# A change to a kernel

A Trainium2 kernel in raw Bass. Each change is traced through the code before it is run; then its result is given, and at the end why.

## The inputs

From the reference program:

~~~python
D_MODEL = 1024
BATCH = 1
SEQ = 128
DEPTH = 2
DEC_BATCH = 1
DEC_SEQ = 128
PAST_LEN = 128
GRID_W = 64
N_EVEN = (DEPTH + 1) // 2
N_ODD = DEPTH // 2
POOL_WINDOWS = (2, 4, 8, 16)
POOL_GROUPS = 4
POOL_GROUP_DIM = D_MODEL // 8
POOL_DIM = POOL_GROUPS * POOL_GROUP_DIM
HEAD_DIM = 64
N_Q_HEADS = (D_MODEL // 2) // HEAD_DIM
N_KV_HEADS = 2
Q_PER_KV = N_Q_HEADS // N_KV_HEADS
Q_DIM = N_Q_HEADS * HEAD_DIM
KV_DIM = N_KV_HEADS * HEAD_DIM
ATTN_WINDOW = 128
ATTN_BLOCK = 128
ATTN_SCALE = HEAD_DIM ** -0.5
ROPE_BASE = 10000.0
ROPE_AXIS_DIM = HEAD_DIM // 2
IN_AB = POOL_DIM + Q_DIM + 2 * KV_DIM
MIX_AB = POOL_DIM + Q_DIM
CONV_DIM = D_MODEL
CONV_WIDTH = 31
N_GROUPS = 4
EXPERTS_PER_GROUP = 4
N_EXPERTS = N_GROUPS * EXPERTS_PER_GROUP
TOP_K_IN_GROUP = 2
EXPERT_HIDDEN = D_MODEL // 2
EPS = 1e-6
NEG_BIG = -1e30
kernel_name = "hybrid_pool_swa_conformer_hmoe_dit_step"
~~~

The reference program's inputs, by name, type and shape:

~~~text
x_prompt: float32 [1, 128, 1024]
x_sample: float32 [1, 128, 1024]
cache_k: float32 [1, 1, 128, 2, 64]
cache_v: float32 [1, 1, 128, 2, 64]
c: float32 [1, 1024]
c_ctx: float32 [1024]
w_ada: float32 [2, 1024, 6144]
b_ada: float32 [2, 6144]
norm_mix_g: float32 [2, 1024]
norm_ffn_g: float32 [2, 1024]
w_in_ab: float32 [1, 1024, 1280]
pool_w: float32 [1, 4, 128, 128]
pool_scale: float32 [1, 512]
attn_sink: float32 [1, 8]
w_out_ab: float32 [1, 1024, 1024]
conv_w1: float32 [1, 1024, 2048]
conv_b1: float32 [1, 2048]
conv_dw: float32 [1, 31, 1024]
conv_dw_b: float32 [1, 1024]
conv_ln_g: float32 [1, 1024]
conv_ln_b: float32 [1, 1024]
conv_w2: float32 [1, 1024, 1024]
conv_b2: float32 [1, 1024]
router_grp: float32 [2, 1024, 4]
router_exp: float32 [2, 4, 1024, 4]
moe_w1: float32 [2, 16, 1024, 512]
moe_w3: float32 [2, 16, 1024, 512]
moe_w2: float32 [2, 16, 512, 1024]
final_g: float32 [1024]
~~~

## The kernel

This version passes the check below. Parts that the changes do not touch are left out, as marked.

~~~python
from contextlib import ExitStack
import numpy as np
import concourse.bass as bass
from concourse import mybir
P = 128
ALU = mybir.AluOpType
ACT = mybir.ActivationFunctionType
F32 = mybir.dt.float32
AX = mybir.AxisListType
D = 1024
DC = D // P
TG = 128
NT = 2 * TG
# ... lines 14 to 17 left out
FC = FF // P
EPS = 1e-6
SCALE = HD ** -0.5
TAPS = 31
HALF = TAPS // 2
UL = TG + 2 * HALF
# ... lines 24 to 32 stand in the diff
LIMIT = CAP + 0.5
TW = 512
C_ID, C_ROT, C_COS, C_SIN, C_CNT, C_SEL, C_IOTA, C_UPPER = 0, 128, 256, 384, 512, 1024, 1026, 1090
C_W = 1218
# ... lines 37 to 51 stand in the diff
             w_in_ab, pool_w, pool_scale, attn_sink, w_out_ab, conv_w1, conv_b1, conv_dw, conv_dw_b,
             conv_ln_g, conv_ln_b, conv_w2, conv_b2, router_grp, router_exp, moe_w1, moe_w3, moe_w2,
             final_g, shape_consts, y_prompt, y_sample, state_k, state_v):
    with ExitStack() as ctx:
# ... lines 56 to 59 left out
        ps = ctx.enter_context(nc.psum_tensor("ps", [P, 8, 512], F32))
        psx = ps[:, 0:4, :].rearrange("p b (h t) -> p (b h) t", h=2)
        ps_part = ps[:, 7, :]
        ps_ada = ps[:, 6, 384:480].rearrange("p (m g) -> p m g", g=2)
        ps_norm = ps[:, 5, 0:NT]
        ps_rank = ps[:, 5, NT + 64:NT + 112].rearrange("p (s e) -> p s e", s=3)
        ps_logit = ps[:, 5, NT:NT + 64].rearrange("p (g j) -> p g j", g=2)
        ring = sb("ring", [P, SLOTS, DC * TW])
        cst = sb("cst", [P, C_W])
        ones = sb("ones", [P, P])
        zrow = sb("zrow", [1, 512])
        xtok = sb("xtok", [P, 2, D])
        diag = xtok[:, :, :].rearrange("p g d -> p (g d)").rearrange("p (n q) -> p n q", q=P)
        xT = sb("xT", [P, DC, NT])
        hT = sb("hT", [P, DC, NT])
        sq = sb("sq", [P, DC, NT])
        vec = sb("vec", [P, V_ROWS])
        bias = sb("bias", [P, 2, 48])
        dw = sb("dw", [P, DC, TAPS])
# ... lines 79 to 81 left out
        csil = sb("csil", [P, DC, 32])
        part = sb("part", [P, 2, TW])
# ... lines 84 to 109 left out
        work = sb("work", [P, 6144])
# ... lines 111 to 116 left out
        upad = work[:, 0:DC * 2 * UL].rearrange("p (c g t) -> p c g t", c=DC, g=2)
        conv = work[:, 2560:2560 + DC * NT].rearrange("p (c t) -> p c t", c=DC)
# ... lines 119 to 133 left out
        rg = sb("rg", [P, 12, 2, 4])
        rs = sb("rs", [P, 12, 2])
# ... lines 136 to 144 left out
        sel = cst[:, C_SEL:C_SEL + 2]
# ... lines 146 to 149 left out
        tiles_used = sem("tiles_used")
# ... lines 151 to 163 left out
        part_ready = sem("part_ready")
        mod_done = sem("mod_done")
        diag_ready = sem("diag_ready")
        diag_used = sem("diag_used")
        dconv_done = sem("dconv_done")
        dconv_ready = sem("dconv_ready")
        mod_taken = sem("mod_taken")
# ... lines 171 to 196 left out
        glu_done = sem("glu_done")
        sig_ready = sem("sig_ready")
        u_ready = sem("u_ready")
        tap_done = sem("tap_done")
# ... lines 201 to 211 left out
        gexp_in = sem("gexp_in")
        gexp_out = sem("gexp_out")
# ... lines 214 to 244 left out
        def wtile(key):
            w = ring[:, TILE[key] % SLOTS, :]
            return w.rearrange("p (k n) -> p k n", k=FC if key[0] == "w2" else DC)
        def landed(eng, key):
            n = TILE[key]
            eng.wait_ge(slot_full[n % SLOTS], 16 * (n // SLOTS + 1))
        def used(eng, key):
            eng.wait_ge(tiles_used, TILE[key] + 1)
# ... lines 253 to 257 left out
        SOURCE = {
# ... lines 259 to 261 left out
            "cw1": lambda l, n: conv_w1[0, :, n * TW:(n + 1) * TW],
            "cw2": lambda l, n: conv_w2[0, :, n * TW:(n + 1) * TW],
# ... lines 264 to 267 left out
        def _(sp):
            def load(key):
                n = TILE[key]
                src = SOURCE[key[0]](key[1], key[2])
                width = src.shape[1]
                dst = ring[:, n % SLOTS, 0:DC * width].rearrange("p (k n) -> p k n", k=DC)
                if n >= SLOTS:
                    sp.wait_ge(tiles_used, n - SLOTS + 1)
                sp.dma_start(dst, src.rearrange("(k p) n -> p k n", p=P)).then_inc(slot_full[n % SLOTS], 16)
            for g, x in enumerate((x_prompt, x_sample)):
                sp.dma_start(xtok[:, g, :], x[0]).then_inc(s_x, 16)
            sp.wait_ge(small_issued, 2)
            for key in STREAM[:TILE["w1", 0, 0]]:
                load(key)
            def load_experts(l):
                first = TILE["w1", l, 0]
                with sp.Fori(0, PAIRS) as i:
                    for j, w in enumerate((moe_w1, moe_w3, moe_w2)):
                        for u in range(2):
# ... lines 287 to 289 left out
                            src = w[l, bass.ds(i * 2 + u, 1)].rearrange("o (k p) n -> p (o k) n", p=P)
                            sp.wait_ge(tiles_used, i * 6 + (n - SLOTS + 1))
                            sp.dma_start(dst, src).then_inc(slot_full[n % SLOTS], 16)
            load_experts(0)
            for key in STREAM[TILE["w2", 0, NE - 1] + 1:TILE["w1", 1, 0]]:
                load(key)
            load_experts(1)
            for g, y in enumerate((y_prompt, y_sample)):
                sp.wait_ge(out_ready[g], 2)
                sp.dma_start(y[0], xtok[:, g, :]).then_inc(s_out, 16)
            sp.wait_ge(s_out, 64)
        @block.tensor
# ... lines 302 to 327 stand in the diff
                    last = mm(dst, ones[:, :], src[:, k, :], k == 0, k == DC - 1)
                last.then_inc(done, 1)
            def norm_sums(n):
                column_sums(ps_norm, sq, sq_ready[n], lambda k: k + 1, ss_done[n])
# ... lines 332 to 343 left out
            for k in range(DC):
                nc.tensor.transpose(ps[:, 5, k * TAPS:(k + 1) * TAPS], rows_dw[:, k * P:(k + 1) * P],
                                    ident[0:TAPS, 0:TAPS])
# ... lines 347 to 349 left out
            pe.wait_ge(s_fill, 2)
            mm(ps[:, 4, 256:256 + NH], ones[0:1, :],
               sinkrow[0:1, :].rearrange("o (i r) -> o r i", r=2)).then_inc(s_vt, 1)
# ... lines 353 to 359 stand in the diff
                for m in range(4):
                    for k in range(DC):
                        if ready is not None and m == 0:
                            pe.wait_ge(ready, k + 1)
                        last = mm(out(m), w[:, k, m * P:(m + 1) * P], hT[:, k, :], k == 0, k == DC - 1)
                last.then_inc(tiles_used, 1)
            project(("in", 0, 0), lambda m: psx[:, m, :], h_ready[0])
            project(("in", 0, 1), lambda m: psx[:, 4 + m, :])
            landed(pe, LAST_IN)
            w = ring[:, TILE[LAST_IN] % SLOTS, 0:DC * 2 * P].rearrange("p (k n) -> p k n", k=DC)
            for k in range(DC):
                mm(ps[:, 4, 0:NT], w[:, k, 0:P], hT[:, k, :], k == 0, k == DC - 1)
            for k in range(DC):
                mm(ps[:, 5, 0:2 * P], hT[:, k, 0:TG], w[:, k, 0:2 * P], k == 0, k == DC - 1)
            for k in range(DC):
                last = mm(ps[:, 4, NT:NT + P], hT[:, k, TG:NT], w[:, k, P:2 * P], k == 0, k == DC - 1)
# ... lines 376 to 382 stand in the diff
            pe.wait_ge(a_ready, 1)
            pe.wait_ge(kv_ready, 1)
            pe.wait_ge(qk_ready, 2)
            for r in range(2):
                lo, hi = 64 * r, 64 * r + 64
                for i in range(4):
                    kv = (2 * i + r) // 4
                    mm(ps[:, r, i * P:(i + 1) * P], qT[lo:hi, i, 0:TG], kT[lo:hi, int(kv != r), 0:TG])
            nc_last = None
            for r in range(2):
                lo, hi = 64 * r, 64 * r + 64
                for i in range(4):
                    kv = (2 * i + r) // 4
                    at = (i % 2) * 2 * P
                    b = 2 + 2 * r + i // 2
                    mm(ps[:, b, at:at + P], qT[lo:hi, i, TG:NT], kT[lo:hi, int(kv != r), TG:NT])
# ... lines 399 to 405 stand in the diff
                last = nc.tensor.transpose(ps[:, n // 4, (n % 4) * P:(n % 4 + 1) * P], probs[:, n, :], ident)
                if n % 4 == 3:
                    last.then_inc(pt_done, 1)
            pe.wait_ge(pt_ready, 6)
            for r in range(2):
                for i in range(4):
# ... lines 412 to 414 left out
                    mm(psx[64 * r:64 * r + 64, i, 0:TG], kvctx[:, P + 64 * kv:P + 64 * kv + 64], probsT[:, h, :])
                    mm(psx[64 * r:64 * r + 64, i, TG:NT], vlat[:, v], probsT[:, 8 + 2 * h, :], True, False)
                    last = mm(psx[64 * r:64 * r + 64, i, TG:NT], cvtok[:, v], probsT[:, 9 + 2 * h, :], False, True)
            last.then_inc(pv_done, 1)
            pe.wait_ge(pooled_ready, 1)
            for m in range(4):
                last = mm(psx[:, 4 + m, :], poolw[:, m, :], apad[:, m, :, APAD:APAD + TG])
            last.then_inc(pool_done, 1)
            pe.wait_ge(mix_ready, 2)
            for n in range(2):
                key = ("out", 0, n)
                landed(pe, key)
                w = wtile(key)
                for m in range(4):
                    for k in range(DC):
                        last = mm(psx[:, 4 * n + m, :], w[:, k, m * P:(m + 1) * P], mixT[:, k, :],
                                  k == 0, k == DC - 1)
                    if m == 1:
                        last.then_inc(y_done[0], 1)
                last.then_inc(tiles_used, 1)
            norm_sums(1)
# ... lines 436 to 443 stand in the diff
                for g in range(2):
                    for k in range(DC):
                        last = nc.tensor.transpose(ps[:, 2 * g + k // 4, (k % 4) * P:(k % 4 + 1) * P],
# ... lines 447 to 452 stand in the diff
                mm(ps_rank[:, 1, :], ones[:, :], mask[:, 0, :], False, True)
                mm(ps_rank[:, 2, :], ones[:, :], mask[:, 0, :], True, False)
                mm(ps_rank[:, 2, :], ones[:, :], mask[:, 1, :], False, True).then_inc(rank_done, 1)
                pe.wait_ge(htok_ready, 4 * l + 4)
                for b in range(4):
                    mm(ps[:, b, :], zrow[0:1, 0:P], zrow[0:1, :])
# ... lines 459 to 463 left out
                with pe.Fori(0, PAIRS) as i:
# ... lines 465 to 467 left out
                    dense = pe.value_load(overflow[0:1, bass.ds(i, 1)], min_val=0, max_val=1)
                    with pe.If(dense == 0):
# ... lines 470 to 473 left out
                        for k in range(DC):
                            for g in range(2):
                                last = mm(ps[:, 4 + k // 4, (k % 4) * P:(k % 4 + 1) * P],
# ... lines 477 to 479 left out
                        for w, bank, j in ((w1, 6, 0), (w3, 7, 2)):
# ... lines 481 to 486 left out
                            for k in range(DC):
                                if j == 0 and k == 4:
                                    pe.wait_ge(hsel_hi, n + 1)
                                for u in range(2):
                                    c = slice(CAP * u, CAP * u + CAP)
                                    last = mm(ps[c, bank, :], hsel[:, k, c], w[u][:, k, :], k == 0, k == DC - 1)
                            last.then_inc(tiles_used, 2)
# ... lines 494 to 502 left out
                        for h in range(2):
                            for f in range(FC):
                                if h == 0 and f % 2 == 0:
                                    pe.wait_ge((hidT_lo, hidT_hi)[f // 2], n + 1)
                                for u in range(2):
                                    c = slice(CAP * u, CAP * u + CAP)
                                    last = mm(ps[c, 4 + h, :], hidT[:, f, c], w2[u][:, f, h * 512:(h + 1) * 512],
# ... lines 510 to 512 left out
                        last.then_inc(tiles_used, 2)
                        pe.wait_ge(ysel_lo, n + 1)
                        for m in range(DC):
# ... lines 516 to 519 left out
                            last = mm(psx[:, m, :], ysel[:, m * P:(m + 1) * P], spread, False, True)
                        last.then_inc(pair_done, 1)
                    with pe.Else():
                        pe.wait_ge(gdiag_ready, n + 1)
                        mm(ps[:, 4, :], ones[:, :], gate_diag).then_inc(gatebc_done, 1)
                        pe.wait_ge(gatebc_ready, n + 1)
                        for u in range(2):
                            tile_landed(u)
                            tile_landed(2 + u)
                            for m in range(FC):
                                for w, at in ((w1[u], 0), (w3[u], NT)):
                                    for k in range(DC):
                                        last = mm(ps[:, 4 + m, at:at + NT], w[:, k, m * P:(m + 1) * P],
# ... lines 533 to 535 left out
                            for f in range(FC):
                                pe.wait_ge(dense_act_ready, n * 2 * FC + (FC * u + f + 1))
                                for m in range(DC):
                                    last = mm(psx[:, m, :], w2[u][:, f, m * P:(m + 1) * P], dense_act[:, f, :],
                                              False, True)
                                    if f == m == 0:
                                        last.then_inc(tiles_used, 1 + 2 * u)
                        last.then_inc(pair_done, 1)
                        pe.sem_inc(spread_done, 1)
                        pe.sem_inc(gather_done, 2)
                        pe.sem_inc(turn_done, 2)
                        pe.sem_inc(ysel_done, 1)
# ... lines 548 to 554 stand in the diff
                    key = ("cw1", 1, h + j)
                    landed(pe, key)
                    w = wtile(key)
                    for m in range(4):
                        b = (4 * h + m) % 6
                        if half == 0 and 4 * h + m >= 6:
                            pe.wait_ge(u_ready, 4 * h + m - 5)
                        for k in range(DC):
                            if h == 0 and half == 0 and m == 0:
                                pe.wait_ge(h_ready[2], k + 1)
                            last = mm(ps[:, b, half * NT:(half + 1) * NT], w[:, k, m * P:(m + 1) * P],
                                      hT[:, k, :], k == 0, k == DC - 1)
# ... lines 567 to 583 stand in the diff
            column_sums(ps[:, 4, 0:NT], sq, csq_ready, lambda k: k + 1, var_done)
            for n in range(2):
                key = ("cw2", 1, n)
                landed(pe, key)
                w = wtile(key)
                for m in range(4):
                    for k in range(DC):
                        if n == 0 and m == 0:
                            pe.wait_ge(cs_ready, k + 1)
                        last = mm(psx[:, 4 * n + m, :], w[:, k, m * P:(m + 1) * P], hT[:, k, :],
# ... lines 594 to 596 left out
                last.then_inc(tiles_used, 1)
            norm_sums(3)
            moe(1, 3)
# ... lines 600 to 607 left out
        def _(act):
# ... lines 609 to 628 left out
            nc.scalar.activation(csil[:, :, 0:2].rearrange("p k g -> p g k"), vec[:, V_CCTX:V_CCTX + 2 * DC].rearrange("p (g k) -> p g k", g=2),
                                 ACT.Silu).then_inc(s_csil, 1)
            def norm_act(n, shift, meanwhile=None):
                for k in range(DC):
                    act.wait_ge(x_ready[n], k + 1)
                    nc.scalar.activation(sq[:, k, :], xT[:, k, :], ACT.Square).then_inc(sq_ready[n], 1)
                act.wait_ge(ss_done[n], 1)
                nc.scalar.activation(root[:, :], ps_norm, ACT.Sqrt, bias=eps[:, 0:1],
                                     scale=1.0 / D).then_inc(root_ready[n], 1)
                if meanwhile is not None:
                    meanwhile()
                if shift is None:
                    return
                for k in range(DC):
                    act.wait_ge(hpre_ready[n], k + 1)
                    for g in range(2):
                        last = nc.scalar.activation(hT[:, k, g * TG:(g + 1) * TG], hT[:, k, g * TG:(g + 1) * TG],
                                                    ACT.Identity, bias=mod[:, shift[0], shift[1] + k, g:g + 1])
                    last.then_inc(h_ready[n], 1)
            def take_part(keys):
                for key in keys:
                    n = ADA[key]
                    used(act, key)
                    if n >= 2:
# ... lines 653 to 659 stand in the diff
                                 psx[:, 0:4, :].rearrange("p c (g t) -> p c g t", g=2), ACT.Copy).then_inc(a_ready, 1)
            act.wait_ge(qkv_done, 1)
            nc.scalar.activation(kvctx[:, :], ps[:, 5, 0:2 * P], ACT.Copy).then_inc(kv_ready, 1)
# ... lines 663 to 669 stand in the diff
                                     bias=nmax[:, 0, h:h + 1], scale=SCALE,
                                     accum_out=rsum[:, 0, h:h + 1]).then_inc(exp_ready, 1)
            for h in range(NH):
                nc.scalar.activation(probs[:, 8 + 2 * h:10 + 2 * h, :],
                                     ps[:, 2 + h // 2, (h % 2) * NT:(h % 2 + 1) * NT].rearrange(
                                         "p (s k) -> p s k", s=2), ACT.Exp,
                                     bias=nmax[:, 1, h:h + 1], scale=SCALE,
# ... lines 677 to 683 stand in the diff
            act.wait_ge(pv_done, 1)
# ... lines 685 to 697 stand in the diff
                    n = i + l * PAIRS
                    dense = act.value_load(overflow[0:1, bass.ds(i, 1)], min_val=0, max_val=1)
                    with act.If(dense == 0):
                        act.wait_ge(gather_done, n * 2 + 1)
                        nc.scalar.activation(hsel[:, 0:4, :], ps[:, 4, :].rearrange("p (k j) -> p k j", k=4),
                                             ACT.Copy).then_inc(hsel_lo, 1)
                        act.wait_ge(tiles_used, i * 6 + (first + 2))
                        nc.scalar.activation(sil, ps[:, 6, :], ACT.Silu).then_inc(sil_ready, 1)
                        act.wait_ge(turn_done, n * 2 + 1)
                        nc.scalar.activation(hidT[:, 0:2, :], ps[:, 6, 0:2 * P].rearrange("p (f j) -> p f j", f=2),
                                             ACT.Copy).then_inc(hidT_lo, 1)
                        act.wait_ge(ysel_done, n + 1)
                        nc.scalar.activation(ysel[:, 0:512], ps[:, 4, :], ACT.Copy).then_inc(ysel_lo, 1)
                        act.sem_inc(dense_sil_ready, 2 * FC)
                    with act.Else():
# ... lines 713 to 718 left out
                                                     ACT.Silu).then_inc(dense_sil_ready, 1)
                        act.sem_inc(hsel_lo, 1)
                        act.sem_inc(sil_ready, 1)
# ... lines 722 to 739 stand in the diff
                            act.wait_ge(dconv_done, before // (TAPS + 1) + 1)
                        else:
# ... lines 742 to 751 stand in the diff
                act.wait_ge(cent_ready, k + 1)
                nc.scalar.activation(sq[:, k, :], conv[:, k, :], ACT.Square).then_inc(csq_ready, 1)
            act.wait_ge(var_done, 1)
            nc.scalar.activation(root[:, :], ps[:, 4, 0:NT], ACT.Sqrt, bias=eps[:, 0:1],
                                 scale=1.0 / D).then_inc(croot_ready, 1)
            for k in range(DC):
                act.wait_ge(cn_ready, k + 1)
                nc.scalar.activation(hT[:, k, :], conv[:, k, :], ACT.Silu, bias=vec[:, V_LNB + k:V_LNB + k + 1],
                                     scale=vec[:, V_LNG + k:V_LNG + k + 1]).then_inc(cs_ready, 1)
            for k in range(DC):
                product(act, y_done[2], "cw2", 1, k)
                nc.scalar.activation(sq[:, k, :], psx[:, k, :], ACT.Identity,
                                     bias=vec[:, V_CB2 + k:V_CB2 + k + 1]).then_inc(yb_ready, 1)
            norm_act(3, (1, 24))
            moe_act(1)
            norm_act(4, None)
            for g in range(2):
                act.wait_ge(out_t, g + 1)
                nc.scalar.activation(xtok[:, g, 0:512], ps[:, 2 * g, :], ACT.Copy).then_inc(out_ready[g], 1)
        @block.gpsimd
        def _(pool):
# ... lines 773 to 775 left out
            vrow(V_CB1, conv_b1[0])
# ... lines 777 to 786 left out
            nc.gpsimd.memset(csil[:, :, :], 0.0).then_inc(s_fill, 1)
            nc.gpsimd.memset(ones[:, :], 1.0)
# ... lines 789 to 795 left out
            for n in range(4):
# ... lines 797 to 799 left out
                nc.gpsimd.tensor_tensor(dst[:, n:4, :, 0:length], src[:, n:4, :, 0:length],
                                        src[:, n:4, :, step:step + length], ALU.add).then_inc(s_pool, 1)
                pool.wait_ge(s_pool, 3 * n + 1)
                lo = APAD - WINDOWS[n] // 2
                nc.gpsimd.tensor_tensor(mean4[:, :, :], dst[:, n, :, lo:lo + TG],
                                        icnt[:, n:n + 1, :].to_broadcast([P, 2, TG]), ALU.mult).then_inc(s_pool, 1)
# ... lines 806 to 812 left out
        def _(dve):
# ... lines 814 to 819 left out
            def take_mod(l, p0, p1):
                dve.wait_ge(mod_done, ADA["ada", l, 2 * p1 - 1] + 1)
                a, b = 8 * p0, 8 * p1
                link(V.tensor_tensor(mod[:, l, a:b, :], ps_ada[:, a:b, :],
                                     bias[:, l, a:b].unsqueeze(2).to_broadcast([P, b - a, 2]), ALU.add))
                for which, p, v in ((0, 1, V_NMIX), (1, 4, V_NFFN)):
                    if p0 <= p < p1:
                        g = vec[:, v + DC * l:v + DC * (l + 1)].unsqueeze(2).to_broadcast([P, DC, 2])
                        link(V.scalar_tensor_tensor(out=gain[:, l, which], in0=mod[:, l, 8 * p:8 * p + 8, :],
                                                    scalar=1.0, in1=g, op0=ALU.add, op1=ALU.mult))
                dve.sem_inc(mod_taken, 1)
# ... lines 831 to 852 left out
            V.tensor_copy(vec[:, :], ps[:, 4, 0:V_ROWS]).then_inc(s_vec, 1)
# ... lines 854 to 864 left out
            take_mod(0, 0, 2)
# ... lines 866 to 876 left out
            V.tensor_tensor(rt[:, 0:4, :], qT[:, :, TG:NT], cos.unsqueeze(1).to_broadcast([P, 4, TG]), ALU.mult)
            link(V.tensor_tensor(rt[:, 4, :], kT[:, 0, TG:NT], cos, ALU.mult))
            dve.wait_ge(rot_done, 1)
            V.tensor_tensor(rt2[:, 0:4, :], ps[:, 2, :].rearrange("p (c t) -> p c t", c=4),
                            sin.unsqueeze(1).to_broadcast([P, 4, TG]), ALU.mult)
            link(V.tensor_tensor(rt2[:, 4, :], ps[:, 4, 0:P], sin, ALU.mult))
            V.tensor_tensor(qT[:, :, TG:NT], rt[:, 0:4, :], rt2[:, 0:4, :], ALU.add).then_inc(qk_ready, 1)
            link(V.tensor_tensor(kT[:, 0, TG:NT], rt[:, 4, :], rt2[:, 4, :], ALU.add))
            V.tensor_copy(kT[0:64, 1, TG:NT], kT[64:128, 0, TG:NT])
            V.tensor_copy(kT[64:128, 1, TG:NT], kT[0:64, 0, TG:NT]).then_inc(qk_ready, 1)
            take_mod(0, 2, 4)
# ... lines 888 to 890 left out
            link(V.scalar_tensor_tensor(out=nmax[:, :, :], in0=smax[:, :, :], scalar=SCALE,
                                        in1=sink[:, :].unsqueeze(1).to_broadcast([P, 2, NH]),
                                        op0=ALU.mult, op1=ALU.max))
            V.tensor_scalar(nmax[:, :, :], nmax[:, :, :], -1.0, None, ALU.mult).then_inc(nmax_ready, 1)
            dve.wait_ge(nmax_ready, 1)
            V.tensor_tensor(esink[:, :, :], nmax[:, :, :], sink[:, :].unsqueeze(1).to_broadcast([P, 2, NH]),
                            ALU.add).then_inc(nmax_ready, 1)
            dve.wait_ge(exp_ready, 17)
            link(V.tensor_tensor(rden[:, :, :], rsum[:, :, :], esink[:, :, :], ALU.add))
            link(V.reciprocal(rden[:, :, :], rden[:, :, :]))
            for h in range(NH):
                last = V.tensor_scalar(probs[:, h, :], probs[:, h, :], rden[:, 0, h:h + 1], None, ALU.mult)
            last.then_inc(probs_ready, 1)
            for h in range(NH):
                last = V.tensor_scalar(probs[:, 8 + 2 * h:10 + 2 * h, :], probs[:, 8 + 2 * h:10 + 2 * h, :],
# ... lines 906 to 912 stand in the diff
                    pt_ready, 1)
            dve.wait_ge(pool_done, 1)
            for m in range(4):
                last = V.tensor_scalar(mixT[:, m, :], psx[:, 4 + m, :], vec[:, V_PSC + m:V_PSC + m + 1], None,
                                       ALU.mult)
# ... lines 918 to 920 left out
            def first_match(out, eq, a, b):
                link(V.tensor_copy(a, eq))
                link(V.tensor_tensor(a[:, :, 1:4], eq[:, :, 1:4], eq[:, :, 0:3], ALU.add))
                link(V.tensor_copy(b, a))
                link(V.tensor_tensor(b[:, :, 2:4], a[:, :, 2:4], a[:, :, 0:2], ALU.add))
                link(V.scalar_tensor_tensor(out=out, in0=b, scalar=1.0, in1=eq, op0=ALU.is_equal, op1=ALU.mult))
            def wide(v, n=4):
                return v.unsqueeze(2).to_broadcast([P, 2, n])
            def route(l):
                dve.wait_ge(route_done, l + 1)
                link(V.tensor_copy(lg[:, :, :], ps_logit[:, :, 0:20]))
                gl = lg[:, :, 16:20]
                gmax, m1, m2, gsum, t0 = rs[:, 4], rs[:, 5], rs[:, 6], rs[:, 7], rs[:, 8]
                link(V.tensor_reduce(gmax, gl, AX.X, ALU.max))
                link(V.tensor_tensor(rg[:, 0], gl, wide(gmax), ALU.subtract))
                link(V.tensor_tensor(rg[:, 2], gl, wide(gmax), ALU.is_equal))
                first_match(rg[:, 3], rg[:, 2], rg[:, 4], rg[:, 5])
                sel = rg[:, 3].unsqueeze(3).to_broadcast([P, 2, 4, 4])
                r4 = r1[:, :, :].rearrange("p g (a e) -> p g a e", a=4)
                link(V.tensor_tensor(r4, lg[:, :, 0:16].rearrange("p g (a e) -> p g a e", a=4), sel, ALU.mult))
                link(V.tensor_reduce(rg[:, 6], r4.rearrange("p g a e -> p g e a"), AX.X, ALU.add))
                link(V.tensor_reduce(m1, rg[:, 6], AX.X, ALU.max))
                link(V.tensor_tensor(rg[:, 2], rg[:, 6], wide(m1), ALU.is_equal))
                first_match(rg[:, 7], rg[:, 2], rg[:, 4], rg[:, 5])
                link(V.scalar_tensor_tensor(out=rg[:, 8], in0=rg[:, 7], scalar=-1e30, in1=rg[:, 6],
                                            op0=ALU.mult, op1=ALU.add))
                link(V.tensor_reduce(m2, rg[:, 8], AX.X, ALU.max))
                link(V.tensor_tensor(rg[:, 2], rg[:, 8], wide(m2), ALU.is_equal))
                first_match(rg[:, 9], rg[:, 2], rg[:, 4], rg[:, 5])
                link(V.tensor_tensor(rg[:, 11], rg[:, 7], rg[:, 9], ALU.add))
                V.tensor_tensor(mask[:, :, :].rearrange("p g (a e) -> p g a e", a=4), sel,
                                rg[:, 11].unsqueeze(2).to_broadcast([P, 2, 4, 4]), ALU.mult).then_inc(mask_ready, 1)
                V.tensor_tensor(rs[:, 0], m1, m1, ALU.subtract)
                V.tensor_tensor(rs[:, 1], m2, m1, ALU.subtract).then_inc(gexp_in, 1)
                dve.wait_ge(gexp_out, 2 * l + 2)
                link(V.tensor_reduce(gsum, rg[:, 1], AX.X, ALU.add))
                link(V.tensor_tensor(t0, rs[:, 2], rs[:, 3], ALU.add))
                link(V.tensor_tensor(t0, t0, gsum, ALU.mult))
                link(V.reciprocal(t0, t0))
                link(V.tensor_tensor(rs[:, 9], rs[:, 2], t0, ALU.mult))
                link(V.tensor_tensor(rs[:, 10], rs[:, 3], t0, ALU.mult))
                link(V.tensor_tensor(rg[:, 7], rg[:, 7], wide(rs[:, 9]), ALU.mult))
                link(V.tensor_tensor(rg[:, 9], rg[:, 9], wide(rs[:, 10]), ALU.mult))
# ... lines 964 to 969 stand in the diff
                V.tensor_scalar(slot[:, :, 0:NE], slot[:, :, 0:NE], -1.0, None, ALU.add)
                link(V.tensor_reduce(crowd[:, :], ps_rank[:, 2, :].rearrange("p (i u) -> p i u", u=2), AX.X, ALU.max))
                V.tensor_scalar(overflow[:, :], crowd[:, :], LIMIT, None, ALU.is_gt).then_inc(gate_ready, 1)
                dve.wait_ge(gate_ready, l + 1)
            def choose(l, i):
                shape = [P, 2, 2, CAP]
                e = slice(0, 2) if i is None else bass.ds(i * 2 + 2, 2)
                first = V.tensor_tensor(pick.rearrange("p g (u j) -> p g u j", u=2),
                                        iota.unsqueeze(1).unsqueeze(1).to_broadcast(shape),
                                        slot[:, :, e].unsqueeze(3).to_broadcast(shape), ALU.is_equal)
                first.then_inc(picked, 1)
                dve.wait_ge(picked, l * (PAIRS + 1) + 1 if i is None else i + (l * (PAIRS + 1) + 2))
                V.tensor_tensor(pick_gate.rearrange("p g (u j) -> p g u j", u=2),
                                pick.rearrange("p g (u j) -> p g u j", u=2),
                                gate[:, :, e].unsqueeze(3).to_broadcast(shape), ALU.mult).then_inc(pick_ready, 1)
            def experts(l):
                first = TILE["w1", l, 0]
                choose(l, None)
                with dve.Fori(0, PAIRS) as i:
                    n = i + l * PAIRS
                    dense = dve.value_load(overflow[0:1, bass.ds(i, 1)], min_val=0, max_val=1)
                    with dve.If(dense == 0):
# ... lines 992 to 997 left out
                        dve.wait_ge(tiles_used, i * 6 + (first + 4))
                        for h in range(2):
                            c = slice(h * 2 * P, (h + 1) * 2 * P)
                            V.tensor_tensor(hid[:, c], sil[:, c], ps[:, 7, c], ALU.mult).then_inc(hid_ready, 1)
# ... lines 1002 to 1005 left out
                        dve.wait_ge(tiles_used, i * 6 + (first + 6))
# ... lines 1007 to 1011 left out
                    with dve.Else():
                        shape = [P, 2, 2, TG]
                        V.tensor_tensor(gate_diag.rearrange("p (u g) t -> p u g t", u=2),
                                        ident.unsqueeze(1).unsqueeze(1).to_broadcast(shape),
                                        gate[:, :, bass.ds(i * 2, 2)].rearrange("p g u -> p u g").unsqueeze(
                                            3).to_broadcast(shape), ALU.mult).then_inc(gdiag_ready, 1)
# ... lines 1018 to 1021 left out
                        for u in range(2):
                            for m in range(FC):
                                turn = FC * u + m + 1
                                dve.wait_ge(dense_sil_ready, n * 2 * FC + turn)
                                V.tensor_tensor(dense_sil[:, m, :], dense_sil[:, m, :], gatebc[:, u, :],
                                                ALU.mult).then_inc(gated, 1)
                                dve.wait_ge(gated, n * 2 * FC + turn)
                                V.tensor_tensor(dense_act[:, m, :], dense_sil[:, m, :], ps[:, 4 + m, NT:2 * NT],
                                                ALU.mult).then_inc(dense_act_ready, 1)
# ... lines 1031 to 1034 left out
                        dve.sem_inc(hidT_hi, 1)
                        dve.sem_inc(ysel_hi, 1)
                dve.wait_ge(pair_done, (l + 1) * PAIRS)
# ... lines 1038 to 1044 stand in the diff
            def glu(m):
                dve.wait_ge(sig_ready, m + 1)
                V.scalar_tensor_tensor(out=upad[:, m, :, HALF:HALF + TG],
                                       in0=ps[:, m % 6, 0:NT].rearrange("p (g t) -> p g t", g=2),
# ... lines 1049 to 1075 stand in the diff
            dve.wait_ge(croot_ready, 1)
            link(V.reciprocal(rstd[:, :], root[:, :]))
            for k in range(DC):
                V.tensor_tensor(conv[:, k, :], conv[:, k, :], rstd[:, :], ALU.mult).then_inc(cn_ready, 1)
            residual(3, sq, 1, 2, lambda k: dve.wait_ge(yb_ready, k + 1))
# ... lines 1081 to 1084 left out
            norm_dve(4, lambda k, g: vec[:, V_FIN + k:V_FIN + k + 1])
# ... lines 1086 to 1088 left out
def shape_constants():
# ... lines 1090 to 1108 left out
    t[:, C_UPPER:C_UPPER + P] = np.triu(np.ones((P, P), np.float32), 1)
    for w, size in enumerate(WINDOWS):
# ... lines 1111 to 1136 left out
~~~

## The check

Each version is built for the chip and then run in the instruction-level simulator with its race detector on. The run must end, and the outputs must be finite and agree with the reference within bounds. A version can fail by a data race, a semaphore race, a deadlock, NaN or inf, wrong values, a read of memory that it has not written, or a refusal by the build. The simulator fills memory that was never written with NaN and refuses most reads of bytes that still belong to an earlier tile.

## Change 1, to the kernel above

~~~diff
--- before.py
+++ after.py
@@ -24,9 +24,11 @@
 WINDOWS = (2, 4, 8, 16)
 APAD = 8
 AL = TG + 2 * APAD
-DVE_CHUNKS = 6
-PE_CHUNKS = tuple(range(DVE_CHUNKS, DC))
+PE_CHUNKS = (0, 7)
+DVE_CHUNKS = ((1, 2, 3), (4, 5, 6))
+UNROLL = 3
 DIAGS = 16
+BLOCK = 8
 SLOTS = 6
 PAIRS = NE // 2
 CAP = 64
@@ -37,15 +39,20 @@
 V_NMIX, V_NFFN, V_FIN, V_CB1, V_DWB, V_LNG, V_LNB, V_CB2, V_PSC, V_CCTX, V_C = (
     0, 16, 32, 40, 56, 64, 72, 80, 88, 92, 100)
 V_ROWS = 108
+def ada_keys(l, *parts):
+    return [("ada", l, 2 * p + h) for p in parts for h in range(2)]
+ADA_NORM_0 = ada_keys(0, 0, 1)
+ADA_PROJ_0 = ada_keys(0, 2, 3)
+ADA_SOFTMAX_0 = ada_keys(0, 4)
+ADA_ROUTE = (ada_keys(0, 5) + ada_keys(1, 0, 1), ada_keys(1, 5))
+ADA_CONV = ada_keys(1, 2, 3, 4)
 def weight_stream():
-    ada = lambda l, parts: [("ada", l, 2 * p + h) for p in parts for h in range(2)]
     moe = lambda l: [(k, l, 2 * i + u) for i in range(PAIRS) for k in ("w1", "w3", "w2") for u in range(2)]
-    return (ada(0, (0, 1)) + [("in", 0, n) for n in range(3)] + ada(0, (2, 3, 4, 5))
-            + [("out", 0, n) for n in range(2)] + moe(0)
-            + ada(1, (0, 1)) + [("cw1", 1, n) for n in (0, 2, 1, 3)] + ada(1, (2, 3, 4, 5))
-            + [("cw2", 1, n) for n in range(2)] + moe(1))
+    return (ADA_NORM_0 + [("in", 0, n) for n in range(3)] + ADA_PROJ_0 + ADA_SOFTMAX_0
+            + [("out", 0, n) for n in range(2)] + ADA_ROUTE[0] + moe(0)
+            + [("cw1", 1, n) for n in (0, 2, 1, 3)] + ADA_CONV
+            + [("cw2", 1, n) for n in range(2)] + ADA_ROUTE[1] + moe(1))
 STREAM = weight_stream()
-ada_keys = lambda l, parts: [("ada", l, 2 * p + h) for p in parts for h in range(2)]
 ADA = {key: n for n, key in enumerate(k for k in STREAM if k[0] == "ada")}
 TILE = {key: n for n, key in enumerate(STREAM)}
 def backbone(nc, x_prompt, x_sample, cache_k, cache_v, c, c_ctx, w_ada, b_ada, norm_mix_g, norm_ffn_g,
@@ -302,26 +309,27 @@
         def _(pe):
             def mm(out, lhsT, rhs, start=True, stop=True):
                 return nc.tensor.matmul(out, lhsT, rhs, start=start, stop=stop, skip_group_check=True)
-            def ada(l, parts):
-                def turn(key):
-                    n = ADA[key]
-                    pe.wait_ge(part_ready, n + 1)
-                    for m in range(4):
-                        last = mm(ps_ada[:, 4 * key[2] + m, :], part[:, n % 2, m * P:(m + 1) * P], sel)
-                    last.then_inc(mod_done, 1)
-                keys = [("ada", l, 2 * p + h) for p in parts for h in range(2)]
+            def ada_rows(key):
+                landed(pe, key)
+                w = wtile(key)
+                if ADA[key]:
+                    pe.wait_ge(part_ready, ADA[key])
+                for k in range(DC):
+                    q = 32 * (k % 4)
+                    last = mm(ps_part[q:q + 32, :], csil[:, k, :], w[:, k, :], k < 4, k >= 4)
+                last.then_inc(tiles_used, 1)
+            def ada_turn(key):
+                n = ADA[key]
+                pe.wait_ge(part_ready, n + 1)
+                for m in range(4):
+                    last = mm(ps_ada[:, 4 * key[2] + m, :], part[:, n % 2, m * P:(m + 1) * P], sel)
+                last.then_inc(mod_done, 1)
+            def ada(keys):
                 for j, key in enumerate(keys):
-                    landed(pe, key)
-                    w = wtile(key)
-                    if ADA[key]:
-                        pe.wait_ge(part_ready, ADA[key])
-                    for k in range(DC):
-                        q = 32 * (k % 4)
-                        last = mm(ps_part[q:q + 32, :], csil[:, k, :], w[:, k, :], k < 4, k >= 4)
-                    last.then_inc(tiles_used, 1)
+                    ada_rows(key)
                     if j:
-                        turn(keys[j - 1])
-                turn(keys[-1])
+                        ada_turn(keys[j - 1])
+                ada_turn(keys[-1])
             def column_sums(dst, src, ready, count, done):
                 for k in range(DC):
                     pe.wait_ge(ready, count(k))
@@ -353,7 +361,7 @@
             pe.wait_ge(s_csil, 1)
             pe.wait_ge(s_prep, 1)
             norm_sums(0)
-            ada(0, (0, 1))
+            ada(ADA_NORM_0)
             def project(key, out, ready=None):
                 landed(pe, key)
                 w = wtile(key)
@@ -376,7 +384,7 @@
             last.then_inc(tiles_used, 1)
             pe.wait_ge(s_kv, 48)
             nc.tensor.transpose(ps[:, 4, NT + P:NT + 2 * P], cktok[:, :], ident).then_inc(qkv_done, 1)
-            ada(0, (2, 3))
+            ada(ADA_PROJ_0)
             pe.wait_ge(qraw_ready, 2)
             mm(ps[:, 2, :], rot, qT[:, :, TG:NT])
             mm(ps[:, 4, 0:P], rot, kT[:, 0, TG:NT]).then_inc(rot_done, 1)
@@ -399,7 +407,7 @@
                     nc_last = mm(ps[:, b, at + P:at + 2 * P], qT[lo:hi, i, TG:NT], ckT[lo:hi, int(kv != r), :])
             nc_last.then_inc(scores_done, 1)
             pe.wait_ge(mod_taken, 2)
-            ada(0, (4, 5))
+            ada(ADA_SOFTMAX_0)
             for n in range(24):
                 if n % 8 == 0:
                     pe.wait_ge(probs_ready, n // 8 + 1)
@@ -436,8 +444,7 @@
             def moe(l, n):
                 for k in range(DC):
                     pe.wait_ge(h_ready[n], k + 1)
-                for g in range(2):
-                    for k in range(DC):
+                    for g in range(2):
                         last = mm(ps_logit[:, g, 0:20], hT[:, k, g * TG:(g + 1) * TG],
                                   wr[:, l, k, :], k == 0, k == DC - 1)
                 last.then_inc(route_done, 1)
@@ -447,6 +454,8 @@
                                                    hT[:, k, g * TG:(g + 1) * TG], ident)
                         if k % 4 == 3:
                             last.then_inc(htok_done, 1)
+                pe.wait_ge(mod_taken, (3, 6)[l])
+                ada(ADA_ROUTE[l])
                 pe.wait_ge(mask_ready, l + 1)
                 mm(ps_rank[:, 0, :], upper, mask[:, 0, :])
                 mm(ps_rank[:, 1, :], upper, mask[:, 1, :], True, False)
@@ -548,7 +557,6 @@
                         pe.wait_ge(pair_done, n + 1)
                         pe.sem_inc(tiles_used, 2)
             moe(0, 1)
-            ada(1, (0, 1))
             norm_sums(2)
             for h in range(2):
                 for half, j in ((0, 0), (1, 2)):
@@ -567,17 +575,22 @@
                         if half and m < 3:
                             last.then_inc(glu_done, 1)
                     last.then_inc(tiles_used, 1)
-            pe.wait_ge(u_ready, DC)
-            for j, k in enumerate(PE_CHUNKS):
-                for t in range(TAPS + 1):
-                    n = j * (TAPS + 1) + t
-                    pe.wait_ge(diag_ready, n + 1)
-                    rows = upad[:, k, :, t:t + TG] if t < TAPS else ones[:, 0:1].unsqueeze(2).to_broadcast([P, 2, TG])
-                    last = mm(ps[:, j, 0:NT], diag[:, n % DIAGS, :], rows, t == 0, t == TAPS)
-                    if t < TAPS:
-                        last.then_inc(diag_used, 1)
-                last.then_inc(dconv_done, 1)
-            ada(1, (2, 3, 4, 5))
+            pe.wait_ge(mod_taken, 5)
+            for n in range(len(PE_CHUNKS) * (TAPS + 1)):
+                j, t = divmod(n, TAPS + 1)
+                k = PE_CHUNKS[j]
+                if t == 0:
+                    pe.wait_ge(u_ready, max(k + 1, 4))
+                pe.wait_ge(diag_ready, n + 1)
+                rows = upad[:, k, :, t:t + TG] if t < TAPS else ones[:, 0:1].unsqueeze(2).to_broadcast([P, 2, TG])
+                last = mm(ps[:, 2 + j, 0:NT], diag[:, n % DIAGS, :], rows, t == 0, t == TAPS)
+                last.then_inc(diag_used if t < TAPS else dconv_done, 1)
+                b = n // BLOCK
+                if n % BLOCK == BLOCK - 1 and b <= len(ADA_CONV):
+                    if b < len(ADA_CONV):
+                        ada_rows(ADA_CONV[b])
+                    if b:
+                        ada_turn(ADA_CONV[b - 1])
             pe.wait_ge(conv_ready, 1)
             pe.wait_ge(dconv_ready, len(PE_CHUNKS))
             column_sums(ps[:, 5, 0:NT], conv, conv_ready, lambda k: 1, mean_done)
@@ -653,7 +666,7 @@
                         act.wait_ge(mod_done, n - 1)
                     nc.scalar.activation(part[:, n % 2, :], ps_part, ACT.Copy).then_inc(part_ready, 1)
             act.wait_ge(s_fill, 2)
-            norm_act(0, (0, 0), lambda: take_part(ada_keys(0, (0, 1))))
+            norm_act(0, (0, 0), lambda: take_part(ADA_NORM_0))
             used(act, ("in", 0, 0))
             act.wait_ge(s_fill, 3)
             nc.scalar.activation(apad[:, :, :, APAD:APAD + TG],
@@ -663,7 +676,7 @@
             act.wait_ge(kv_ready, 1)
             act.dma_start(state_k[0, 0].rearrange("t h d -> t (h d)"), kvctx[:, 0:P]).then_inc(s_out, 16)
             act.dma_start(state_v[0, 0].rearrange("t h d -> t (h d)"), kvctx[:, P:2 * P]).then_inc(s_out, 16)
-            take_part(ada_keys(0, (2, 3)))
+            take_part(ADA_PROJ_0)
             act.wait_ge(nmax_ready, 1)
             for h in range(NH):
                 nc.scalar.activation(probs[:, h, :], ps[:, h // 4, (h % 4) * P:(h % 4 + 1) * P], ACT.Exp,
@@ -677,7 +690,7 @@
                                      accum_out=rsum[:, 1, h:h + 1]).then_inc(exp_ready, 1)
             act.wait_ge(nmax_ready, 2)
             nc.scalar.activation(esink[:, :, :], esink[:, :, :], ACT.Exp).then_inc(exp_ready, 1)
-            take_part(ada_keys(0, (4, 5)))
+            take_part(ADA_SOFTMAX_0)
             for b in (1, 3, 5):
                 act.wait_ge(pt_done, b + 1)
                 nc.scalar.activation(probsT[:, 4 * b:4 * b + 4, :], ps[:, b, :], ACT.Copy).then_inc(pt_ready, 1)
@@ -685,13 +698,14 @@
             nc.scalar.activation(mixT[:, 4:8, :], psx[:, 0:4, :], ACT.Copy).then_inc(mix_ready, 1)
             norm_act(1, (0, 24))
             def moe_act(l):
-                act.wait_ge(gexp_in, l + 1)
-                nc.scalar.activation(rs[:, 2:4, :], rs[:, 0:2, :], ACT.Exp).then_inc(gexp_out, 1)
-                nc.scalar.activation(rg[:, 1], rg[:, 0], ACT.Exp).then_inc(gexp_out, 1)
                 for b in range(4):
                     act.wait_ge(htok_done, 4 * l + b + 1)
                     nc.scalar.activation(htok[:, b // 2, (b % 2) * 512:(b % 2 + 1) * 512], ps[:, b, :],
                                          ACT.Copy).then_inc(htok_ready, 1)
+                take_part(ADA_ROUTE[l])
+                act.wait_ge(gexp_in, l + 1)
+                nc.scalar.activation(rs[:, 2:4, :], rs[:, 0:2, :], ACT.Exp).then_inc(gexp_out, 1)
+                nc.scalar.activation(rg[:, 1], rg[:, 0], ACT.Exp).then_inc(gexp_out, 1)
                 act.wait_ge(gate_ready, l + 1)
                 first = TILE["w1", l, 0]
                 with act.Fori(0, PAIRS) as i:
@@ -722,18 +736,19 @@
                         act.sem_inc(hidT_lo, 1)
                         act.sem_inc(ysel_lo, 1)
             moe_act(0)
-            take_part(ada_keys(1, (0, 1)))
             norm_act(2, (1, 0))
-            for m in range(DC):
-                if m % 4 == 3:
-                    used(act, ("cw1", 1, 2 + m // 4))
-                else:
-                    act.wait_ge(glu_done, 3 * (m // 4) + m % 4 + 1)
-                nc.scalar.activation(sq[:, m, :], ps[:, m % 6, NT:2 * NT], ACT.Sigmoid,
-                                     bias=vec[:, V_CB1 + DC + m:V_CB1 + DC + m + 1]).then_inc(sig_ready, 1)
-            for j, k in enumerate(PE_CHUNKS):
-                for t in range(TAPS + 1):
-                    n = j * (TAPS + 1) + t
+            def sigmoids(a, b):
+                for m in range(a, b):
+                    if m % 4 == 3:
+                        used(act, ("cw1", 1, 2 + m // 4))
+                    else:
+                        act.wait_ge(glu_done, 3 * (m // 4) + m % 4 + 1)
+                    nc.scalar.activation(sq[:, m, :], ps[:, m % 6, NT:2 * NT], ACT.Sigmoid,
+                                         bias=vec[:, V_CB1 + DC + m:V_CB1 + DC + m + 1]).then_inc(sig_ready, 1)
+            def diagonals(b):
+                for n in range(b * BLOCK, (b + 1) * BLOCK):
+                    j, t = divmod(n, TAPS + 1)
+                    k = PE_CHUNKS[j]
                     if n >= DIAGS:
                         before = n - DIAGS
                         if before % (TAPS + 1) == TAPS:
@@ -742,10 +757,19 @@
                             act.wait_ge(diag_used, before - before // (TAPS + 1) + 1)
                     tap = dw[:, k, t:t + 1] if t < TAPS else vec[:, V_DWB + k:V_DWB + k + 1]
                     nc.scalar.activation(diag[:, n % DIAGS, :], ident, ACT.Copy, scale=tap).then_inc(diag_ready, 1)
+            blocks = len(PE_CHUNKS) * (TAPS + 1) // BLOCK
+            sigmoids(0, 4)
+            diagonals(0)
+            diagonals(1)
+            sigmoids(4, DC)
+            for b in range(blocks):
+                if b < len(ADA_CONV):
+                    take_part(ADA_CONV[b:b + 1])
+                if b + 2 < blocks:
+                    diagonals(b + 2)
             for j, k in enumerate(PE_CHUNKS):
                 act.wait_ge(dconv_done, j + 1)
-                nc.scalar.activation(conv[:, k, :], ps[:, j, 0:NT], ACT.Copy).then_inc(dconv_ready, 1)
-            take_part(ada_keys(1, (2, 3, 4, 5)))
+                nc.scalar.activation(conv[:, k, :], ps[:, 2 + j, 0:NT], ACT.Copy).then_inc(dconv_ready, 1)
             act.wait_ge(mean_done, 1)
             nc.scalar.activation(mean[:, :], ps[:, 5, 0:NT], ACT.Copy, scale=1.0 / D).then_inc(mean_ready, 1)
             for k in range(DC):
@@ -906,7 +930,7 @@
                                        rden[:, 1, h:h + 1], None, ALU.mult)
                 if h % 4 == 3:
                     last.then_inc(probs_ready, 1)
-            take_mod(0, 4, 6)
+            take_mod(0, 4, 5)
             for b in (0, 2, 4):
                 dve.wait_ge(pt_done, b + 1)
                 V.tensor_copy(probsT[:, 4 * b:4 * b + 4, :], ps[:, b, :].rearrange("p (n k) -> p n k", n=4)).then_inc(
@@ -964,6 +988,12 @@
                 link(V.tensor_tensor(rg[:, 10], rg[:, 7], rg[:, 9], ALU.add))
                 link(V.tensor_tensor(gate[:, :, 0:NE].rearrange("p g (a e) -> p g a e", a=4), sel,
                                      rg[:, 10].unsqueeze(2).to_broadcast([P, 2, 4, 4]), ALU.mult))
+                dve.wait_ge(mod_done, ADA[ADA_ROUTE[l][-1]] + 1)
+                if l == 0:
+                    take_mod(0, 5, 6)
+                    take_mod(1, 0, 2)
+                else:
+                    take_mod(1, 5, 6)
                 dve.wait_ge(rank_done, l + 1)
                 link(V.scalar_tensor_tensor(out=slot[:, :, 0:NE], in0=ps_rank[:, 0:2, :], scalar=1.0,
                                             in1=mask[:, :, :], op0=ALU.add, op1=ALU.mult))
@@ -1038,7 +1068,6 @@
             route(0)
             experts(0)
             residual(2, psx, 0, 5, lambda k: None)
-            take_mod(1, 0, 2)
             norm_dve(2, lambda k, g: gain[:, 1, 0, k, g:g + 1])
             link(V.memset(upad[:, :, :, :], 0.0))
             cv = [conv[:, k, :].rearrange("p (g t) -> p g t", g=2) for k in range(DC)]
@@ -1049,27 +1078,29 @@
                                        scalar=vec[:, V_CB1 + m:V_CB1 + m + 1],
                                        in1=sq[:, m, :].rearrange("p (g t) -> p g t", g=2),
                                        op0=ALU.add, op1=ALU.mult).then_inc(u_ready, 1)
-            def convolve(a, b):
-                dve.wait_ge(u_ready, b)
-                base, n = TAPS * a, b - a
-                for k in range(a, b):
+            def convolve(r):
+                chunks = DVE_CHUNKS[r]
+                base, n = TAPS * len(chunks) * r, len(chunks)
+                for k in chunks:
                     V.tensor_scalar(cv[k], upad[:, k, :, 0:TG], dw[:, k, 0:1], vec[:, V_DWB + k:V_DWB + k + 1],
                                     ALU.mult, ALU.add).then_inc(tap_done, 1)
-                with dve.Fori(1, TAPS) as t:
-                    for k in range(a, b):
-                        dve.wait_ge(tap_done, t * n + (base + k - a + 1 - n))
-                        V.scalar_tensor_tensor(out=cv[k], in0=upad[:, k, :, bass.ds(t, TG)],
-                                               scalar=dw[:, k, bass.ds(t, 1)], in1=cv[k],
-                                               op0=ALU.mult, op1=ALU.add).then_inc(tap_done, 1)
-                dve.wait_ge(tap_done, TAPS * b)
+                with dve.Fori(0, (TAPS - 1) // UNROLL) as i:
+                    for s in range(UNROLL):
+                        tap = i * UNROLL + (s + 1)
+                        for j, k in enumerate(chunks):
+                            dve.wait_ge(tap_done, i * (UNROLL * n) + (base + s * n + j + 1))
+                            V.scalar_tensor_tensor(out=cv[k], in0=upad[:, k, :, bass.ds(tap, TG)],
+                                                   scalar=dw[:, k, bass.ds(tap, 1)], in1=cv[k],
+                                                   op0=ALU.mult, op1=ALU.add).then_inc(tap_done, 1)
+                dve.wait_ge(tap_done, base + TAPS * n)
             for m in range(4):
                 glu(m)
-            convolve(0, 4)
+            convolve(0)
             for m in range(4, DC):
                 glu(m)
-            convolve(4, DVE_CHUNKS)
+            convolve(1)
             dve.sem_inc(conv_ready, 1)
-            take_mod(1, 2, 6)
+            take_mod(1, 2, 5)
             dve.wait_ge(mean_ready, 1)
             for k in range(DC):
                 V.tensor_tensor(conv[:, k, :], conv[:, k, :], mean[:, :], ALU.subtract).then_inc(cent_ready, 1)
~~~

### Trace

1. The hunks, in order.
 - Constants: `PE_CHUNKS` becomes (0, 7), `DVE_CHUNKS` two triples, with `UNROLL` 3 and `BLOCK` 8.
 - Stream: ada key groups are regrouped and `TILE` renumbered.
 - PE `ada` is split into `ada_rows` (bank 7, `part_ready`, `tiles_used`) and `ada_turn` (bank 6, `mod_done`).
 - PE calls use the new groups; the softmax one drops part 5.
 - PE `moe`: the router loop nest over `ps_logit` (bank 5) changes, and `mod_taken` plus `ada(ADA_ROUTE[l])` are added.
 - PE convolution: banks 2 and 3, ada interleaved by blocks.
 - ACT: `take_part` moved, `moe_act` reordered, `sigmoids`/`diagonals` added.
 - DVE: `take_mod` regrouped and partly moved into `route`; `convolve` unrolled by 3.

2. Ada numbering. NORM_0 is 0-3, PROJ_0 4-7, SOFTMAX_0 8-9, ROUTE[0] 10-15, CONV 16-21, ROUTE[1] 22-23. `take_mod` waits for `mod_done` at `ADA["ada", l, 2 * p1 - 1] + 1`: (0,4,5) gives 10, (0,5,6) 12, (1,0,2) 16, (1,2,5) 22, (1,5,6) 24. Each equals the last turn of the parts it takes plus one. `mod_taken` runs 1 to 7 in the order (0,0,2), (0,2,4), (0,4,5), (0,5,6), (1,0,2), (1,2,5), (1,5,6). PE waits for 2, 3, 5, 6 before groups 8, 10, 16, 22, so bank 6 is free of the DVE read each time. Closed.

3. Is each modulation part present before use? Norm 1 needs parts 3 and 4 of layer 0, taken by (0,2,4) and (0,4,5); `gain` for part 4 falls inside 4 <= p < 5. `residual(2, psx, 0, 5, ...)` runs after `route(0)`. Norm 2 needs (1,0,2), now in `route(0)`. Residual 3 and norm 3 need parts 2, 3, 4 of layer 1, from (1,2,5). All are written first.

4. Stream order against PE order: 4 + 3 + 4 + 2 + 2 + 6 = 21 tiles before `moe(0)`, all in `STREAM[:TILE["w1", 0, 0]]`. Then experts, cw1, CONV, cw2, ROUTE[1], experts, as PE consumes them. The expert waits partly left out use `first`, and the printed ones scale with it.

5. Can `moe` deadlock? PE issues logits, transposes, then `pe.wait_ge(mod_taken, (3, 6)[l])`, already given earlier by DVE. ACT copies `htok`, then takes parts, then waits `gexp_in`. DVE supplies `gexp_in` from `route_done` alone, then waits `gexp_out`, then `mod_done` 16 or 24, then `rank_done`. PE gives `rank_done` after `mask_ready`, which precedes these DVE waits. No cycle. `take_mod` reads bank 6 after all turns, while PE can only touch rank in bank 5 and the zero writes to banks 0 to 3; experts' bank 6 work depends on later `gate_ready`/`pick_ready` products.

6. Router loop. The new nest is `for k`: `pe.wait_ge(h_ready[n], k + 1)`; `for g in range(2)`: `mm(ps_logit[:, g, 0:20], ..., k == 0, k == DC - 1)`. `ps_logit = ps[:, 5, NT:NT + 64]`, so g=0 has columns 256-275 and g=1 has 288-307 of bank 5, both on all 128 partitions because the stationary operand has TG = 128 columns. Are two groups now open in one bank and all its quadrants?
 - k=0, g=0, start: bank 5's bits are cleared, columns 256-275 written, their bits set.
 - k=0, g=1, start: the Trainium skill's PSUM page states that a first matmul clears the written bits, not the data, of the whole 2 KiB bank over the quadrants written. The bits of 256-275 are cleared; 288-307 are written and set.
 - k=1, g=0, no start: the bits of 256-275 are clear, so the product overwrites the k=0 partial and sets the bits.
 - k=1, g=1: the bits are set, so it adds.
 - k=4 and k=7: both add.
 Group 0 ends as the sum over k=1..7, missing features 0-127; group 1 is complete. The old nest finished g=0 before g=1's start, leaving a finished sum whose data survives. `skip_group_check=True` is passed in `mm`, so that matmul check is not applied to these groups, and the same page says no error is raised.

7. Does anything restore the loss? `route` does `V.tensor_copy(lg[:, :, :], ps_logit[:, :, 0:20])` and nothing adds the k=0 term. Prompt tokens in both layers get group and expert logits short by one eighth of the contraction. `gmax`, `m1`, `m2`, the mask, the slots and the gates are all built from them. The values stay finite; chosen experts change for many prompt tokens. Sample tokens keep correct logits.

8. Other interleaved starts. `ada_rows` starts k<4 in four different quadrants, and k>=4 adds in the same ones. The expert matmuls put u=0 and u=1 on partitions 0-63 and 64-127, again separate quadrants. These close.

9. Convolution on PE. There are 64 steps. At n=0 the wait is `u_ready` 4, so glu of m=0..3 has read banks 2 and 3, whose sigmoids came before. At n=32, k=7 waits for 8. After n=7, `ada_rows` 16 needs `part_ready` 16, from ROUTE[0]. After n=15, rows 17 need `part_ready` 17 from ACT's b=0 `take_part`, which follows `sigmoids(4, DC)`; those need only the cw1 matmuls and the early glus. After n=23, rows 18 need ACT's b=1 part, whose `mod_done` 16 is already met. The last turn comes at b=6.

10. Diagonals: n=16 waits `diag_used` 1; n=47 has before=31 and waits `dconv_done` 1, given at n=31; n=63 has before=47 and waits `diag_used` 47, and taps 0..47 less n=31 make 47. ACT produces block b+2 after part b, and PE needs it only after rows b+1. No cycle.

11. `convolve`: base 0 then 93, n=3. First wait is base+1, the tap-0 result of its chunk; i=5, s=1, j=2 waits base+51, that chunk's result after tap 16, before tap 17. The last is i=9, s=2, tap 30, waiting up to base+90; the end wait is base+93. Chunks 1-6 are written by DVE and 0, 7 by ACT, so all of `conv` exists before the mean sums, guarded by `conv_ready` and `dconv_ready` 2. Closed.

12. Weighing: no race, cycle or unwritten read appears in the printed lines. The router accumulation is faulty on every schedule, since PE matmuls run in program order. The forecast is finite but wrong prompt outputs.

Verdict before the run: it gives wrong values (chance of passing: 5 in 100).

### Result

The version failed with a data race.

~~~text
RaceCondition: Single-core race (core 0)
READ(work) without proper synchronization with prior op WRITE(work) which is DVE instruction #272, but this READ is only synchronized with DVE instructions through #270.
Prior Instruction I-3419 : DVE TensorScalarPtr wait:S[sig_ready]>=2 out=[dt.float32@work_set+331:[[6144, 128], [158, 2], [1, 128]]] in=[dt.float32@ps_set+512:[[4096, 128], [1, 256]], dt.float32@vec_set+41:[[108, 128], [1, 1]], dt.float32@sq_set+256:[[2048, 128], [1, 256]]] op0=AluOpType.add reverse0=False op1=AluOpType.mult reverse1=False apply_transpose=False is_tensor_scalar_addr=False is_scalar_tensor_tensor=True is_tensor_tensor_scan=False negate_second_output=False  update:S[u_ready]++1
Current Instruction I-3424 : DVE TensorScalarPtr out=[dt.float32@work_set+2816:[[6144, 128], [1, 256]]] in=[dt.float32@work_set+316:[[6144, 128], [158, 2], [1, 128]], dt.float32@dw_set+31:[[248, 128], [1, 1]], dt.float32@vec_set+57:[[108, 128], [1, 1]]] op0=AluOpType.mult reverse0=False op1=AluOpType.add reverse1=False apply_transpose=False is_tensor_scalar_addr=False is_scalar_tensor_tensor=False is_tensor_tensor_scan=False negate_second_output=False  update:S[tap_done]++1
~~~

## Trying a fix

The message says the DVE READ of `work` at offset 316 (I-3424, two rows of 128 at pitch 158) is ordered only after DVE #270, while the WRITE at 331 is DVE #272 (I-3419). In `upad`, 316 is 2 * 158, the start of chunk 1; 331 adds `HALF` = 15, so I-3419 is `glu(1)`. I-3424 is tap 0 of chunk 1 in `convolve(0)`. The change dropped `dve.wait_ge(u_ready, b)`, so neither triple waits for its glus. The read needs a count, not queue order: 4 for chunks 1 to 3 and 7 for 4 to 6, which `chunks[-1] + 1` gives in one place. Steps 6 and 7 find a second fault: both router groups use a start in bank 5. Only the group at g = 0 may start there; g = 1 then finds its bits clear and overwrites.

~~~diff
--- before.py
+++ after.py
@@ -447,5 +447,5 @@
                     for g in range(2):
                         last = mm(ps_logit[:, g, 0:20], hT[:, k, g * TG:(g + 1) * TG],
-                                  wr[:, l, k, :], k == 0, k == DC - 1)
+                                  wr[:, l, k, :], k == 0 and g == 0, k == DC - 1)
                 last.then_inc(route_done, 1)
                 for g in range(2):
@@ -1082,4 +1082,5 @@
                 chunks = DVE_CHUNKS[r]
                 base, n = TAPS * len(chunks) * r, len(chunks)
+                dve.wait_ge(u_ready, chunks[-1] + 1)
                 for k in chunks:
                     V.tensor_scalar(cv[k], upad[:, k, :, 0:TG], dw[:, k, 0:1], vec[:, V_DWB + k:V_DWB + k + 1],
~~~

The waits for 4 and 7 follow the glus that supply those counts, so they order every tap-0 read and cannot block. One start clears bank 5 over all four quadrants; both groups then overwrite at k = 0 and add afterwards, so the logits are complete. The new risk is the start-free first matmul at g = 1, which relies on whole-bank clearing. Left-out lines may also hide another ordering fault, but the printed counts close. Chance of passing: 85 in 100.

The patched version passed the check.

The run confirms that the patched version, which was not run on a chip, passes with both hunks: no race is reported and the values agree. The wait cures the race and gives up nothing of the change. The single start keeps the new router loop. No run tested either hunk alone. The message bears out the first; that the second was needed rests on the reading of steps 6 and 7. The caution over left-out lines is a guess.

## Why change 1 failed

The rule that decides the case comes from the message: a read must be synchronized with the earlier write, even on one engine. The Trainium skill's VectorE page agrees that queue order does not make a same-engine read-after-write safe. Before the change the wait on `u_ready`, for 4 and then 6, protected these lines.

Chip harm from the lost wait is unclear. That page measured stale reads between consecutive operations, and one intervening DVE operation removed them. Here `glu(2)` and `glu(3)` intervene, but the measurement guarantees nothing.

For the second fault the PSUM page's rule is that two groups open in one bank and quadrant cannot both start; a start on the first matmul alone serves both groups if their columns are disjoint.

The trace in hindsight. Step 11 failed. It checked `tap_done` and the readers of `conv`, then wrote "Closed", without asking who writes `upad` and which wait orders that write before tap 0. The minus line `dve.wait_ge(u_ready, b)` showed the lost wait; its absence from the new `convolve` needed only a comparison. The `u_ready` waits of step 9 are on PE and do not help DVE. Step 12's "no race" repeats the error.

Steps 6 and 7 named a second fault, the two logit groups started in one bank and quadrant. By the rule above it is real and would give wrong sums on a chip, but the race stopped the run first, so that outcome was never seen. The patched version mends it with the race, by a start at g = 0 alone. Step 12 made it the forecast because the race had been missed. The recounted numbers of steps 2, 4, 10 and 11 hold.

To carry over. When a loop helper is rewritten, list each wait of the removed body, including one on a semaphore raised by the same engine, and find in the new body what still orders that producer's write before the first read.
